# A change to a kernel

A Trainium2 kernel in raw Bass. Each change is traced through the code before it is run; then its result is given, and at the end why.

## The inputs

From the reference program:

~~~python
D_MODEL = 1024
BATCH = 1
SEQ = 256
DEPTH = 1
HEAD_DIM = 64
DSA_GROUPS = ((128, 1), (512, 4), (2048, 16))
DSA_HEADS_PER_GROUP = 4
DSA_HEADS = DSA_HEADS_PER_GROUP * len(DSA_GROUPS)
MOBA_HEADS = 8
MOBA_BLOCK = 256
MOBA_TOPK = 3
MOBA_Q_CHUNK = 64
D_FF = ((8 * D_MODEL // 3 + 127) // 128) * 128
DSA_WIDTH = DSA_HEADS * HEAD_DIM
MOBA_WIDTH = MOBA_HEADS * HEAD_DIM
DSA_OUT = DSA_HEADS_PER_GROUP * HEAD_DIM
IN_WIDTH = 3 * DSA_WIDTH + 3 * MOBA_WIDTH + 2 * D_MODEL
EPS = 1e-6
NEG = -1e30
f32 = jnp.float32
DEPTH_2 = 2
N_Q_A = 16
N_KV_A = 2
GROUP_A = N_Q_A // N_KV_A
WINDOW = 128
BLOCK = 128
N_H_B = 16
ROT_DIM = HEAD_DIM // 4
ROPE_THETA = 500000.0
D_FF_2 = -(-8 * D_MODEL // (3 * 256)) * 256
N_MIXERS = 2
N_A = (DEPTH_2 + 1) // 2
N_B = DEPTH_2 // 2
QKV_A = (N_Q_A + 2 * N_KV_A) * HEAD_DIM
QKV_B = 3 * N_H_B * HEAD_DIM
_drawn_inputs = setup_inputs
def setup_inputs(seed=0):
    out = dict(first_inputs(seed))
    for name, value in second_inputs(seed + 1).items():
        if name != "x":
            out[name + "_2"] = value
    return out
def setup_inputs(seed=0):
    import zlib
    import numpy as np
    out = dict(_drawn_inputs(seed))
    spreads = {}
    factors = {'norm_ffn1': 5.695,
     'norm_mix': 6.612,
     'norm_ffn2': 7.26,
     'norm_final': 2.768,
     'ada_b_2': 3.764,
     'norm1_g_2': 4.204,
     'q_norm_a_2': 8.0,
     'k_norm_a_2': 8.0,
     'sinks_a_2': 32.297,
     'norm2_g_2': 6.08}
    for name, (base, spread) in spreads.items():
        noise = np.random.default_rng([zlib.crc32(name.encode()), seed]).standard_normal(out[name].shape)
        drawn = base * np.exp(spread * noise) if base else spread * noise
        out[name] = __import__('jax').numpy.asarray(drawn.astype(out[name].dtype))
    for name, factor in factors.items():
        out[name] = (out[name] * factor).astype(out[name].dtype)
    return out
~~~

## The kernel

This version passes the check below. Parts that the changes do not touch are left out, as marked.

~~~python
import itertools
from contextlib import ExitStack
import numpy as np
import concourse.bass as bass
from concourse import mybir
ACT = mybir.ActivationFunctionType
ALU = mybir.AluOpType
AX = mybir.AxisListType
F32 = mybir.dt.float32
F32R = mybir.dt.float32r
I32 = mybir.dt.int32
P = 128
D = 1024
S = 256
KT = D // P
FF = 2816
NJ = FF // P
HD = 64
# ... lines 19 to 23 left out
NW = 8
LEAD = NW - 2
FIRST = 2
TAIL = 5
# ... lines 28 to 41 left out
def spread(units, ada, start=13, end=8):
# ... lines 43 to 80 left out
COPIED_BY_ACT = (1, 3, 5, 8, 10, 12, 14)
NEXT_NORM = {0: 1, 1: 3, 2: 5}
# ... lines 83 to 90 left out
        self.sem, self.step, self.n, self.at, self.counted = sem, step, 0, {}, False
    def tick(self, *events):
        self.n += self.step
        for event in events:
            event = event if isinstance(event, tuple) else (event,)
            assert self.at.get(event, self.n) == self.n, event
            self.at[event] = self.n
        self.at[()] = self.n
        return self.sem, self.step
    def of(self, *event):
        return self.sem, self.at[event] if self.counted else self.at.get(event, 1)
# ... lines 102 to 106 left out
    def wait_ge(self, sem, value):
        if self.seen.get(id(sem), 0) < value:
            self.seen[id(sem)] = value
            self.e.wait_ge(sem, value)
# ... lines 111 to 113 left out
def program(nc: bass.Bass, io, out):
    ctx = ExitStack()
    sb = lambda name, shape, dt=F32: ctx.enter_context(nc.sbuf_tensor(name, shape, dt))
# ... lines 117 to 120 left out
    res = [sb(f"res{t}", [P, D]) for t in range(2)]
    xn = [sb(f"xn{t}", [P, D]) for t in range(2)]
    X2 = sb("x2", [P, KT, 2, S], F32R)
    XH, XL = X2[:, :, 0, :], X2[:, :, 1, :]
    HH, HL = sb("hh", [P, KT, S], F32R), sb("hl", [P, KT, S], F32R)
# ... lines 126 to 128 left out
    ident = sb("ident", [P, P])
# ... lines 130 to 133 left out
    ARENA = 7160
    arena = sb("arena", [P, ARENA + 5896])
    PS = ctx.enter_context(nc.psum_tensor("ps", [P, 8 * 512], F32))
    AR = lambda off, n: arena[:, off:off + n]
    VEC = [AR(ARENA + D * i, D) for i in range(5)]
    bank = lambda b, n=512, off=0: PS[:, 512 * b + off:512 * b + off + n]
    halves = lambda x: [x[:, 0:512], x[:, 512:1024]]
    RES, XN = [halves(res[t]) for t in range(2)], [halves(xn[t]) for t in range(2)]
# ... lines 142 to 152 left out
    rstd = [col(3) for _ in range(2)]
# ... lines 154 to 157 left out
    q_scale, k_scale = small_pair[:, 0:1], small_pair[:, 1:2]
    neg_sink = col(16)
# ... lines 160 to 181 left out
    QT = [AR(S * i, S) for i in range(KT)]
    QK = [AR(2304 + 1152 * t, 1152) for t in range(2)]
    SV = [AR(4608 + P * t, P) for t in range(2)]
# ... lines 185 to 196 stand in the diff
    ksp = [AR(4096 + 768 * i, 768) for i in range(2)]
    kat = AR(5632, 768)
    kab = [xn[i][:, 0:768] for i in range(2)]
    unseen, below = AR(6400, P), AR(6528, P)
    sh, sl = (x[:, 5:8, :].rearrange("p f c -> p (f c)") for x in (HH, HL))
# ... lines 202 to 210 left out
    def pair_width(k):
        kind, hp, t = M_PAIRS[k]
        return M_GROUPS[kind] * P * (t + 1)
# ... lines 214 to 219 stand in the diff
    raw_place = {u: i for i, u in enumerate(units)}
    n_groups = -(-len(units) // GROUP)
    mixer_at, second_at, window_at = (raw_place[u] // GROUP for u in (("tq", "v1", 0), ("tm", "gu1", 0), ("tq", "qkv2", 0)))
# ... lines 223 to 227 left out
    place = {}
    def final_rows(q, t):
        return FINAL[t] if q == 3 else XN[t]
# ... lines 231 to 241 left out
    formed = signal("formed")
    w_hi, w_lo = signal("w_hi"), signal("w_lo")
    x_hi, x_lo = signal("x_hi"), signal("x_lo")
    ada = signal("ada")
    acted = signal("acted")
    vec = signal("vec")
    pooled = signal("pooled")
    def raw(u):
        i = raw_place[u]
        g, at = i // GROUP, i % GROUP
# ... lines 252 to 261 left out
    def mm(e, o, a, b, start, stop):
        return e.matmul(o, a, b, start=start, stop=stop)
# ... lines 264 to 355 left out
    def tensor(pe):
        e = pe.e
        evicted = {b: [] for b in range(8)}
        taken = [0]
        def claim(b):
            for s in evicted[b]:
                pe.wait_ge(*s)
            evicted[b] = None
        def take(tag):
            n = taken[0]
            assert weights[n] == tag, (weights[n], tag)
            taken[0] += 1
            return n
# ... lines 369 to 402 left out
        def x_side(q):
            return lambda k, t: (XH[:, k, P * t:P * t + P], XL[:, k, P * t:P * t + P],
                                 x_hi.of("x", q, t, k // 4), x_lo.of("x", q, t, k // 4))
# ... lines 406 to 419 left out
        def transposed(src, ready, b, *event):
            claim(b)
            place[event] = b
            pe.wait_ge(*ready)
            for i in range(4):
                x = e.transpose(bank(b, P, P * i), src[:, P * i:P * i + P], ident[:])
            x.then_inc(*formed.tick(event))
        def phase(tags, side, ks, head, tail, name, turn, evictions, first=True, base=0, before_last=None, mid=None,
                  prelude=None):
# ... lines 429 to 452 left out
        def move(q, t, turn):
            for half in range(2):
                b = next(turn)
                transposed(final_rows(q, t)[half], vec.of("out", q, t, half), b, "x", q, t, half)
                evicted[b] = [x_lo.of("x", q, t, half)]
        def boundary(q, turn):
            def mid(x):
                if x == 2:
                    move(q, 0, turn)
            return mid
        def residual(q):
            return lambda t, c: vec.of("sum" if q in (1, 2, 3) else "gated", q, t, c)
# ... lines 465 to 499 left out
        def mixer(q):
# ... lines 501 to 530 left out
            def pair_values(j):
# ... lines 532 to 538 left out
                for x in range(n_v):
                    g, kt = x // (t + 1), x % (t + 1)
# ... lines 541 to 548 left out
            for k in range(len(M_PAIRS) + 2):
                if k < len(M_PAIRS):
# ... lines 551 to 555 left out
                    for g in range(M_GROUPS[kind]):
# ... lines 557 to 560 left out
                        for half in range(2):
                            at, rows = pair_scores(k, half) + w * g, slice(HD * half, HD * half + HD)
# ... lines 563 to 586 left out
            def upward(name, m):
                kt, t0 = (2, 0) if name == "a" else (4, 2)
# ... lines 589 to 597 left out
                for k in range(kt):
                    at = P * (kt * (m % per) + k)
                    pe.wait_ge(*x_hi.of("y", t0 + k))
                    pe.wait_ge(*x_lo.of("y", t0 + k))
# ... lines 602 to 604 left out
                z.then_inc(*formed.tick(("up", name, m), *([("used", n)] if m % per == per - 1 else [])))
# ... lines 606 to 610 left out
            merged_side = lambda k, t: (XH[:, k, P * t:P * t + P], XL[:, k, P * t:P * t + P],
                                        x_hi.of("merged", k), x_lo.of("merged", k))
# ... lines 613 to 622 stand in the diff
                    pe.wait_ge(*w_hi.of(n))
                    pe.wait_ge(*w_lo.of(n))
                    for kk in range(4):
                        k, cs = 4 * h + kk, slice(256 * kk, 256 * kk + 256)
                        xh, xl, hi, lo = x_side(q)(k, t)
                        pe.wait_ge(*hi)
                        mm(e, bank(b, 256), xh, WH[:, n % NW, cs], k == 0, False)
                        mm(e, bank(b, 256), xh, WL[:, n % NW, cs], False, False)
                        pe.wait_ge(*lo)
                        i = mm(e, bank(b, 256), xl, WH[:, n % NW, cs], False, k == KT - 1)
# ... lines 633 to 647 stand in the diff
                for i in range(4):
# ... lines 649 to 725 stand in the diff
                  lambda t, c: vec.of("v3", t) if c else acted.of("v3", t), before_last=lambda: move(q, 1, turn))
            y_side = lambda k, t: ((HH if k < 5 else XH)[:, k % 5, P * t:P * t + P], (HL if k < 5 else XL)[:, k % 5, P * t:P * t + P],
                                   x_hi.of("yk", k), x_lo.of("yk", k))
# ... lines 729 to 732 left out
            def outward(k, t):
                n = take(("tm", "wo_b", k)) if t else N["tm", "wo_b", k]
                for c in range(2):
                    token_major(n, y_side, k, t, c, k == 0, False, 0, *([("used", n)] if (t, c) == (0, 1) else []))
            def scores(p):
# ... lines 738 to 743 left out
                rows = [slice(HD * h, HD * h + HD) for h in range(2)]
# ... lines 745 to 760 left out
            def values(p):
                claim(4)
                pe.wait_ge(*vec.of("v3", 1))
                pe.wait_ge(*acted.of("weigh", p))
                for h in range(2):
                    mm(e, bank(4)[HD * h:HD * h + HD, 0:256], KV[0][:, P * p + HD * h:P * p + HD * h + HD],
                       kat[:, 384 * h:384 * h + 256], True, False)
                for h in range(2):
                    x = mm(e, bank(4)[HD * h:HD * h + HD, P:256], KV[1][:, P * p + HD * h:P * p + HD * h + HD],
                           kat[:, 384 * h + 256:384 * h + 384], False, True)
                x.then_inc(*formed.tick(("values", "k", p)))
                evicted[4] = [x_lo.of("yk", p)]
# ... lines 773 to 797 left out
            ks = list(range(KT - TAIL, KT))
            phase([("tm", "wo_b", k) for k in ks], y_side, ks, 0, TAIL, "wo_b", turn, residual(6), first=False,
                  mid=boundary(6, turn))
        turn = itertools.cycle([4, 5, 6, 7])
# ... lines 802 to 811 left out
    def vector(dv):
# ... lines 813 to 830 left out
        def low_to(n):
            while split[0] < len(units) and (units[split[0]][0] == "ada" or N[units[split[0]]] <= n):
                u = units[split[0]]
                if u[0] == "ada":
                    condition(u[1], u[2])
                else:
                    low_half(N[u])
                split[0] += 1
        def at(n, limit=None):
            low_to(n + LEAD - 1 if limit is None else limit)
        def x_low(q, t):
            for half in range(2):
                dv.wait_ge(*x_hi.of("x", q, t, half))
                ps = bank(place["x", q, t, half]).rearrange("p (f c) -> p f c", f=4)
                cut = lambda x: x[:, 4 * half:4 * half + 4, P * t:P * t + P]
                e.tensor_tensor(cut(XL), ps, cut(XH).bitcast(F32), ALU.subtract).then_inc(*x_lo.tick(("x", q, t, half)))
# ... lines 847 to 850 left out
                e.scalar_tensor_tensor(r, b, FACTOR[q], r, ALU.mult, ALU.add).then_inc(*vec.tick(("sum", q, t, c)))
# ... lines 852 to 859 left out
                e.tensor_tensor(RES[t][c], RES[t][c], XN[t][c], ALU.add).then_inc(*vec.tick(("sum", q, t, c)))
# ... lines 861 to 869 left out
                e.scalar_tensor_tensor(x, r, 32.0, GAIN[slot][c], ALU.mult, ALU.mult).then_inc(*vec.tick(("gained", q, t, c)))
# ... lines 871 to 912 left out
        def boundary(q, name, n):
            for c in range(2):
                residual(q, 0, c, name)
                gained(q, 0, c)
            mean_square(q, 0)
            normalised(q, 0)
            residual(q, 1, 0, name)
            x_low(q, 0)
            gained(q, 1, 0)
            residual(q, 1, 1, name)
            gained(q, 1, 1)
            mean_square(q, 1)
            normalised(q, 1, (n + 4, n + 5))
# ... lines 926 to 946 left out
                e.tensor_tensor(xn[t][:, 0:512], wide[t], bank(5 + 2 * t), ALU.mult).then_inc(*vec.tick(("rows", i, t)))
# ... lines 948 to 953 left out
                        e.tensor_tensor(cut(HL), bank(place["rows", i, t]).rearrange("p (f c) -> p f c", f=4),
                                        cut(HH).bitcast(F32), ALU.subtract).then_inc(*x_lo.tick(("h4", i, t)))
# ... lines 956 to 980 left out
                    e.tensor_tensor(BOTH, gain_sb[:, 1, :], VEC[0], ALU.mult).then_inc(*vec.tick(("both",)))
# ... lines 982 to 985 left out
        def angles():
# ... lines 987 to 1020 left out
            mid = nearest(near, 2.0 ** -9)
# ... lines 1022 to 1027 left out
            low = scaled(turns, -c0[2])
            for k, c in ((mid, c9[2]), (far, c20[2]), (turns, -c0[1]), (mid, c9[1]), (far, c20[1])):
                low = add_product(tmp(), k, c, low)
# ... lines 1031 to 1036 left out
            e.tensor_scalar(both_angles[:, 16:32], both_angles[:, 0:16], 0.5, None, ALU.mult).then_inc(*vec.tick(("angles",)))
            dv.wait_ge(*acted.of("sines"))
            square = tmp()
            step(e.tensor_tensor(square, sines[:, 16:32], sines[:, 16:32], ALU.mult))
            view = trig.rearrange("p (t x f) -> p t x f", t=2, x=2)
            step(e.tensor_scalar(view[:, :, 0, :], square.rearrange("p (t f) -> p t f", t=2), -2.0, 1.0, ALU.mult, ALU.add))
            e.tensor_copy(view[:, :, 1, :], sines[:, 0:16].rearrange("p (t f) -> p t f", t=2)).then_inc(*vec.tick(("trig",)))
# ... lines 1044 to 1052 stand in the diff
            x_low(q, 1)
            for k in range(3, KT):
                at(N["tm", "v1", k])
# ... lines 1056 to 1061 left out
            def y_low(tile_):
                dv.wait_ge(*x_hi.of("y", tile_))
                e.tensor_tensor(HL[:, tile_, :], bank(4, S), HH[:, tile_, :].bitcast(F32), ALU.subtract).then_inc(
                    *x_lo.tick(("y", tile_)))
            for k in range(len(M_PAIRS) + 2):
                if k < len(M_PAIRS):
# ... lines 1068 to 1070 left out
                    for half in range(2):
# ... lines 1072 to 1074 left out
                        else:
                            i_tab, off = 4 + h // 3, 384 * (h % 3)
# ... lines 1077 to 1109 left out
            for m in range(KT):
                for name in "ab":
# ... lines 1112 to 1115 left out
                    dv.wait_ge(*formed.of("p tiles", "m", len(M_PAIRS) - 1, 0))
                    if m > 1:
                        dv.wait_ge(*x_lo.of("merged", m - 2))
                    e.tensor_tensor(MTMP[m % 2][name == "b"], bank(place["up", name, m], S), gate_at[2 * m + (name == "b")],
                                    ALU.mult).then_inc(*vec.tick(("up", name, m)))
                if m:
                    merge_low(m - 1)
            merge_low(KT - 1)
# ... lines 1124 to 1131 stand in the diff
                e.tensor_reduce(ss[:, cols], heads(squares), axis=AX.X, op=ALU.add).then_inc(*vec.tick(("head sum", t, h0)))
                dv.wait_ge(*vec.of("head sum", t, h0))
                e.tensor_scalar(ss[:, cols], ss[:, cols], float(HD * EPS), None, ALU.add).then_inc(*vec.tick(("head ss", t, h0)))
            def turned_heads(t, h0, n, src, with_turn):
                cols = slice(18 * t + h0, 18 * t + h0 + n)
                dst = heads(QK[t][:, HD * h0:HD * (h0 + n)])
                dv.wait_ge(*pooled.of("head power", t, h0))
                e.tensor_tensor(dst, heads(src), rs[:, cols].unsqueeze(2).to_broadcast([P, n, HD]), ALU.mult).then_inc(
# ... lines 1140 to 1145 left out
                dv.wait_ge(*vec.of("head", t, h0))
                for i, x in enumerate((x1, x2, x2, x1)):
                    p = e.tensor_tensor(parts[i], x, TURN[t][:, i, h0:h0 + n, :], ALU.mult)
                p.then_inc(*vec.tick(("turning", t, h0)))
                dv.wait_ge(*vec.of("turning", t, h0))
# ... lines 1151 to 1172 stand in the diff
                    dv.wait_ge(*formed.of("scores", "w", i))
                    dv.wait_ge(*window_in.of())
                    dv.wait_ge(*pooled.of("sinks"))
                    if i > 3:
                        dv.wait_ge(*formed.of("p tiles", "w", i - 4))
# ... lines 1178 to 1222 stand in the diff
        def stick(q):
            n = N["tm", "v3", 0]
            low_to(n + TAIL - 1)
            x_low(q, 1)
# ... lines 1227 to 1231 left out
            def masked(p):
                dv.wait_ge(*formed.of("scores", "k", p))
                dv.wait_ge(*pooled.of("unseen"))
                v = score_pair(p).rearrange("p h (b c) -> p h b c", b=4)[:, :, 0:3:2, :]
                e.tensor_tensor(v, v, unseen.unsqueeze(1).unsqueeze(1).to_broadcast([P, 2, 2, P]), ALU.add).then_inc(
# ... lines 1237 to 1246 left out
            def y_low(m):
                lo, hi = ((HL, HH) if m < 5 else (XL, XH))
                dv.wait_ge(*x_hi.of("yk", m))
                e.tensor_tensor(lo[:, m % 5, :], bank(4, 256), hi[:, m % 5, :].bitcast(F32), ALU.subtract).then_inc(
                    *x_lo.tick(("yk", m)))
# ... lines 1252 to 1291 left out
        for t in range(2):
            for c in range(2):
# ... lines 1294 to 1296 left out
                for where in range(0, 512, cols):
                    cut = lambda x: x[:, where:where + cols]
# ... lines 1299 to 1303 left out
    def scalar(ac):
        e = ac.e
        done = [0]
        def high_to(n):
            while done[0] <= min(n, len(weights) - 1):
                m = done[0]
                src, there = raw(weights[m])
                ac.wait_ge(*there)
                if m >= NW:
                    ac.wait_ge(*formed.of("used", m - NW))
                e.activation(WH[:, m % NW, :], src, ACT.Copy).then_inc(*w_hi.tick(m))
                done[0] += 1
        def at(n, limit=None):
            high_to(n + LEAD if limit is None else limit)
        def x_high(q, t):
            for half in range(2):
                ac.wait_ge(*formed.of("x", q, t, half))
                e.activation(XH[:, 4 * half:4 * half + 4, P * t:P * t + P],
                             bank(place["x", q, t, half]).rearrange("p (f c) -> p f c", f=4), ACT.Copy).then_inc(
                    *x_hi.tick(("x", q, t, half)))
# ... lines 1324 to 1337 left out
        def boundary(q, n):
            square(q, 0, 0)
            square(q, 0, 1)
            x_high(q, 0)
            square(q, 1, 0)
            high_to(n + 4)
            square(q, 1, 1)
            high_to(n + 5)
# ... lines 1346 to 1399 left out
        def mixer(q):
# ... lines 1401 to 1413 left out
            def projection(name, m):
                at(N["fm", name, m])
                ac.wait_ge(*formed.of("fm", name, m))
                if name[0] == "g":
                    i = 2 * m + (name == "gb")
                    ac.wait_ge(*(formed.of("scores", "m", 3) if i < 12 else formed.of("values", "m", 3)))
                    dst, factor = gate_at[i], 1.0
                else:
                    dst, factor = tile[name, m], -0.125 if name[0] == "q" else 1.0
# ... lines 1423 to 1426 left out
            def y_high(tile_, j):
                ac.wait_ge(*formed.of("values", "m", j))
                e.activation(HH[:, tile_, :], bank(4, S), ACT.Copy).then_inc(*x_hi.tick(("y", tile_)))
# ... lines 1430 to 1464 left out
            def merge_high(m):
                ac.wait_ge(*pooled.of("up sum", m))
                e.activation(XH[:, m, :], MTMP[m % 2][0], ACT.Copy).then_inc(*x_hi.tick(("merged", m)))
# ... lines 1468 to 1479 left out
            merge_high(KT - 1)
            n = ending([("tm", "w_out", k) for k in range(KT)], TAIL)
# ... lines 1482 to 1530 stand in the diff
                    for h in range(2):
                        stat, d = 16 * t + 2 * m + h, SSC[i % 4][:, w * h:w * h + w]
                        ac.wait_ge(*vec.of("low", "w", i, h))
# ... lines 1534 to 1562 stand in the diff
        def stick(q):
            n = N["tm", "v3", 0]
            ac.wait_ge(*pooled.of("below"))
            e.activation(tri[:], below, ACT.Copy).then_inc(*acted.tick(("tri",)))
# ... lines 1567 to 1570 left out
            for t in range(2):
                ac.wait_ge(*formed.of("v3", t, 0))
                e.activation(KV[t][:, 0:512], bank(2 * t), ACT.Copy).then_inc(*acted.tick(("v3", t)))
            e.preload_act_table_set("natural_log_exp_and_others")
            def projection(name, m):
# ... lines 1576 to 1579 left out
                e.activation(kqk[m % 4][name == "k3"], bank(place["fm", name, m], S), ACT.Copy,
                             scale=0.125 if name == "q3" else 1.0).then_inc(*acted.tick((name, m)))
# ... lines 1582 to 1600 left out
            def y_high(m):
                hi = HH if m < 5 else XH
                ac.wait_ge(*formed.of("values", "k", m))
                e.activation(hi[:, m % 5, :], bank(4, 256), ACT.Copy).then_inc(*x_hi.tick(("yk", m)))
# ... lines 1605 to 1638 left out
    def gpsimd(po):
        e = po.e
        def power(q, t):
# ... lines 1642 to 1652 left out
                e.tensor_tensor(rstd[t][:, 0:1], msq[t], mhalf[:, 0:1], ALU.pow).then_inc(*pooled.tick(("power", q, t)))
# ... lines 1654 to 1657 left out
            e.tensor_tensor(RES[t][0], RES[t][0], XN[t][0], ALU.add).then_inc(*pooled.tick(("sum", q, t, 0)))
# ... lines 1659 to 1678 left out
        e.tensor_scalar(neg_sink, neg_sink, -1.0, None, ALU.mult).then_inc(*pooled.tick(("sinks",)))
        po.wait_ge(*vec.of("trig"))
# ... lines 1681 to 1687 left out
        for t in range(2):
            for c in range(2):
                po.wait_ge(*vec.of("sum", 3, t, c))
                po.wait_ge(*acted.of("final gain"))
# ... lines 1692 to 1699 stand in the diff
            e.tensor_tensor(rs[:, cols], ss[:, cols], mhalf[:, 0:n], ALU.pow).then_inc(*pooled.tick(("head power", t, h0)))
        def turned_heads(h0):
            dst = heads(QK[1][:, HD * h0:HD * (h0 + 8)])
            x1, x2 = dst[:, :, 0:8], dst[:, :, 8:16]
            parts = [t_[:, 0:64].rearrange("p (h f) -> p h f", f=8) for t_ in turn_tmp]
            po.wait_ge(*vec.of("turned", 0, 8))
            po.wait_ge(*vec.of("head", 1, h0))
            if h0:
                po.wait_ge(*pooled.of("turned", 1, 0))
# ... lines 1709 to 1711 left out
            po.wait_ge(*pooled.of("turning", h0))
            e.tensor_tensor(x1, parts[0], parts[1], ALU.subtract)
            e.tensor_tensor(x2, parts[2], parts[3], ALU.add).then_inc(*pooled.tick(("turned", 1, h0)))
        head_power(0, 16, 2)
        head_power(1, 16, 2)
# ... lines 1717 to 1724 stand in the diff
                gated_sum(q, t)
                power(q, t)
        e.memset(unseen, 0.0).then_inc(*pooled.tick(("unseen zero",)))
        po.wait_ge(*pooled.of("unseen zero"))
# ... lines 1729 to 1731 left out
        po.wait_ge(*pooled.of("below one"))
# ... lines 1733 to 1761 left out
def lay_out(inputs):
    a = {k: np.asarray(v) for k, v in inputs.items()}
    w_in = a["w_in"][0]
    heads = [i + 8 * b for i in range(8) for b in range(2)]
# ... lines 1766 to 1843 left out
~~~

## The check

Each version is built for the chip and then run in the instruction-level simulator with its race detector on. The run must end, and the outputs must be finite and agree with the reference within bounds. A version can fail by a data race, a semaphore race, a deadlock, NaN or inf, wrong values, a read of memory that it has not written, or a refusal by the build. The simulator fills memory that was never written with NaN and refuses most reads of bytes that still belong to an earlier tile.

## Change 1, to the kernel above

~~~diff
--- before.py
+++ after.py
@@ -185,12 +185,11 @@
     TURN = [AR(ROT + 576 * t, 576).rearrange("p (i h f) -> p i h f", i=4, h=18) for t in range(2)]
     turn_tmp = [AR(6016 + 64 * i, 64) for i in range(4)]
     mask = AR(6272, S)
-    KB = AR(6528, 2 * S)
-    keys = KB.rearrange("p (h c) -> p h c", h=2)
+    keys = AR(6528, S)
     SSC = halves(VEC[0]) + halves(VEC[1])
     SPT = XN[0] + halves(QK[0][:, 0:1024])
     neg_w, total_w, inverse_w, extra_w = (stats[:, 32 * i:32 * i + 32] for i in range(4))
-    y_at = {(0, 0): XN[1][0], (0, 1): XN[1][1], (1, 0): QK[1][:, 0:512], (1, 1): QK[1][:, 512:1024]}
+    spread_out = AR(ARENA + 5 * D, 512)
     heads = lambda x: x.rearrange("p (h d) -> p h d", d=HD)
     KV = [AR(D * t, D) for t in range(2)]
     kqk = [[AR(2048 + 512 * i + 256 * j, 256) for j in range(2)] for i in range(4)]
@@ -214,6 +213,9 @@
     def pair_head(k, g, half):
         kind, hp, t = M_PAIRS[k]
         return 4 * g + 2 * hp + half
+    def window_scores(i, h):
+        return bank(4 + h, P * (i // 8 + 1), 256 * (i % 2))
+    Y_BANK = (7, 2, 3, 7)
     units = unit_list()
     weights = [u for u in units if u[0] != "ada"]
     N = {u: n for n, u in enumerate(weights)}
@@ -613,10 +615,11 @@
             phase([("tm", "w_out", k) for k in range(KT)], merged_side, list(range(KT)), 0, TAIL, "w_out", turn, residual(2),
                   mid=boundary(2, turn))
         def sliding(q):
-            turn = itertools.cycle([4, 5, 6, 7])
-            pair = []
+            pair = [take(("tq", "qkv2", i)) for i in range(2)]
+            for k in range(KT):
+                take(("tm", "qkv2", k))
             def quarter(t):
-                b = next(turn)
+                b = 4 + t
                 claim(b)
                 place["quarter", q, t] = b
                 for h, n in enumerate(pair):
@@ -633,15 +636,29 @@
                     if h or t:
                         i.then_inc(*formed.tick(*([("quarter", q, t)] if h else []), *([("used", n)] if t else [])))
                 evicted[b] = [acted.of("kv", t), vec.of("head", t, 16)]
-            def turn_k(t):
-                b = next(turn)
+            def queries(k, t, c):
+                n = N["tm", "qkv2", k]
+                events = ([("qkv2", t, c)] if k == KT - 1 else []) + ([("used", n)] if (t, c) == (1, 1) else [])
+                token_major(n, x_side(q), k, t, c, k == 0, k == KT - 1, 0, *events)
+                if k == KT - 1:
+                    evicted[2 * t + c] = [vec.of("head", t, 8 * c)]
+            y_side = lambda k, t: (HH[:, k, P * t:P * t + P], HL[:, k, P * t:P * t + P],
+                                   x_hi.of("yw", t, k // 4), x_lo.of("yw", t, k // 4))
+            def outward(k, t, c):
+                n = N["tm", "wo_a", k]
+                events = ([("wo_a", t, c)] if k == KT - 1 else []) + ([("used", n)] if (t, c) == (1, 1) else [])
+                token_major(n, y_side, k, t, c, k == 0, k == KT - 1, 0, *events)
+                if k == KT - 1:
+                    evicted[2 * t + c] = [residual(4)(t, c)]
+            def turn_k():
+                b = 7
                 claim(b)
-                place["turn k", t] = b
-                pe.wait_ge(*vec.of("turned", t, 16))
-                e.transpose(bank(b, P), QK[t][:, 1024:1152], ident[:]).then_inc(*formed.tick(("turn k", t)))
-                evicted[b] = [acted.of("k", t, 1)]
-            def turn_q(t, c):
-                b = next(turn)
+                for t in range(2):
+                    pe.wait_ge(*vec.of("turned", t, 16))
+                    z = e.transpose(bank(b, P, P * t), QK[t][:, 1024:1152], ident[:])
+                z.then_inc(*formed.tick(("turn k",)))
+                evicted[b] = [acted.of("k")]
+            def turn_q(t, c, b):
                 claim(b)
                 place["turn q", t, c] = b
                 pe.wait_ge(*(pooled if t else vec).of("turned", t, 8 * c))
@@ -649,77 +666,94 @@
                     z = e.transpose(bank(b, P, P * i), QK[t][:, 512 * c + P * i:512 * c + P * i + P], ident[:])
                 z.then_inc(*formed.tick(("turn q", t, c)))
                 evicted[b] = [acted.of("q", t, c)]
-            def y_turn(t, x, b=None):
-                b = next(turn) if b is None else b
-                transposed(y_at[t, x], vec.of("y", "w", t, x), b, "y turn", t, x)
-                evicted[b] = [x_lo.of("yw", t, x)]
-            def attention(i):
-                nonlocal turn
+            def scores(i):
+                t, m = i // 8, i % 8
+                pe.wait_ge(*acted.of("q", t, m // 4))
+                pe.wait_ge(*acted.of("k"))
+                if i > 1:
+                    pe.wait_ge(*vec.of("low", "w", i - 2, 1))
+                else:
+                    claim(4)
+                    claim(5)
+                for h in range(2):
+                    rows = slice(HD * h, HD * h + HD)
+                    z = mm(e, window_scores(i, h), QT[m][rows, P * t:P * t + P], keys[rows, 0:P * (t + 1)], True, True)
+                z.then_inc(*formed.tick(("scores", "w", i)))
+                evicted[4] = evicted[5] = [vec.of("low", "w", i, 1)]
+            def p_tiles(i):
+                claim(6)
+                pe.wait_ge(*acted.of("p", "w", i, 1))
+                for y in range(0, 2 * P * (i // 8 + 1), P):
+                    z = e.transpose(bank(6, P, y), SSC[i % 4][:, y:y + P], ident[:])
+                z.then_inc(*formed.tick(("p tiles", "w", i)))
+                evicted[6] = [(acted if i in COPIED_BY_ACT else vec).of("pt", "w", i)]
+            def values(i):
+                t, m = i // 8, i % 8
+                b = Y_BANK[i // 4]
+                if m % 4 == 0:
+                    claim(b)
+                pe.wait_ge(*(acted if i in COPIED_BY_ACT else vec).of("pt", "w", i))
+                for kt in range(t + 1):
+                    for h in range(2):
+                        at = P * ((t + 1) * h + kt)
+                        z = mm(e, bank(b, P, P * (m % 4))[HD * h:HD * h + HD, :], SV[kt][:, HD * h:HD * h + HD],
+                               SPT[i % 4][:, at:at + P], kt == 0, kt == t)
+                z.then_inc(*formed.tick(("values", "w", i)))
+                evicted[b] = [vec.of("y", "w", i // 4)]
+            def spread_sums(g, b):
+                claim(b)
+                place["spread", g] = b
+                pe.wait_ge(*vec.of("inverse", "w", g))
+                for j in range(4):
+                    z = e.transpose(bank(b, P, P * j), spread_out[:, P * j:P * j + P], ident[:])
+                z.then_inc(*formed.tick(("spread", g)))
+                evicted[b] = [acted.of("spread", g)]
+            quarter(0)
+            for k in range(4):
+                for c in range(2):
+                    queries(k, 0, c)
+            for half in range(2):
+                transposed(final_rows(q, 1)[half], vec.of("out", q, 1, half), 6 + half, "x", q, 1, half)
+                evicted[6 + half] = [x_lo.of("x", q, 1, half)]
+            quarter(1)
+            for ks in ((4, 5), (6, 7)):
+                for c in range(2):
+                    for k in ks:
+                        queries(k, 0, c)
+            for k in range(4):
+                for c in range(2):
+                    queries(k, 1, c)
+            turn_k()
+            turn_q(0, 0, 6)
+            for k in range(KT):
+                take(("tm", "wo_a", k))
+            for i in range(19):
                 if i < 16:
-                    t, m = i // 8, i % 8
-                    w = P * (t + 1)
-                    if i == 2:
-                        turn_q(0, 1)
-                    if i == 8:
-                        turn = itertools.cycle([2, 3])
-                    claim(i % 2)
-                    pe.wait_ge(*acted.of("q", t, m // 4))
-                    pe.wait_ge(*acted.of("k", 1, 1))
-                    mm(e, bank(i % 2, 2 * w), QT[m][:, P * t:P * t + P], KB if t else keys[:, :, 0:P], True, True).then_inc(
-                        *formed.tick(("scores", "w", i)))
-                    evicted[i % 2] = [vec.of("low", "w", i, 1)]
-                if i == 7:
-                    turn_q(1, 0)
-                    turn_q(1, 1)
-                if i == 9:
-                    y_turn(0, 0, 4)
-                if i == 13:
-                    y_turn(0, 1, 5)
-                if i == 16:
-                    y_turn(1, 0, 4)
-                j = i - 2
-                if 0 <= j < 16:
-                    t, m = j // 8, j % 8
-                    b = next(turn)
-                    claim(b)
-                    place["p tiles", "w", j] = b
-                    pe.wait_ge(*acted.of("p", "w", j, 1))
-                    for y in range(0, 2 * P * (t + 1), P):
-                        z = e.transpose(bank(b, P, y), SSC[j % 4][:, y:y + P], ident[:])
-                    z.then_inc(*formed.tick(("p tiles", "w", j)))
-                    evicted[b] = [(acted if j in COPIED_BY_ACT else vec).of("pt", "w", j)]
-                j = i - 3
-                if 0 <= j < 16:
-                    t, m = j // 8, j % 8
-                    pe.wait_ge(*(acted if j in COPIED_BY_ACT else vec).of("pt", "w", j))
-                    b, at = 4 + 2 * t + m // 4, HD * (2 * m % 8)
-                    if m % 4 == 0:
-                        claim(b)
-                    for x in range(2 * (t + 1)):
-                        h, kt = x // (t + 1), x % (t + 1)
-                        z = mm(e, bank(b, HD, at + HD * h), SPT[j % 4][:, P * x:P * x + P], SV[kt][:, HD * h:HD * h + HD],
-                               kt == 0, kt == t)
-                    z.then_inc(*formed.tick(("values", "w", j)))
-                    if m % 4 == 3:
-                        evicted[b] = [vec.of("y", "w", t, m // 4)]
-            def middle(x):
-                if x == 0:
-                    turn_k(0)
-                    turn_k(1)
-                    turn_q(0, 0)
-                if x in (2, 4):
-                    attention(x // 2 - 1)
-            pair += [take(("tq", "qkv2", i)) for i in range(2)]
-            phase([("tm", "qkv2", k) for k in range(KT)], x_side(q), list(range(KT)), 3, 5, "qkv2", turn,
-                  lambda t, c: vec.of("head", t, 8 * c), before_last=lambda: move(q, 1, turn), mid=middle, prelude=quarter)
-            turn = itertools.cycle([6, 7])
-            for i in range(2, 19):
-                attention(i)
-            turn = itertools.cycle([4, 5, 6, 7])
-            y_side = lambda k, t: (HH[:, k, P * t:P * t + P], HL[:, k, P * t:P * t + P],
-                                   x_hi.of("yw", t, k // 4), x_lo.of("yw", t, k // 4))
-            phase([("tm", "wo_a", k) for k in range(KT)], y_side, list(range(KT)), KT - TAIL, TAIL, "wo_a", turn, residual(4),
-                  before_last=lambda: y_turn(1, 1), mid=boundary(4, turn))
+                    scores(i)
+                if i in (2, 7, 11):
+                    turn_q(*{2: (0, 1, 7), 7: (1, 0, 0), 11: (1, 1, 7)}[i])
+                if 2 <= i < 18:
+                    p_tiles(i - 2)
+                if i in (6, 10, 14, 18):
+                    spread_sums(i // 4 - 1, {6: 1, 10: 7, 14: 2, 18: 6}[i])
+                if i > 2:
+                    values(i - 3)
+                if i < 8:
+                    queries(4 + i % 4, 1, i // 4)
+                elif i < 12:
+                    for k in (2 * (i % 2), 2 * (i % 2) + 1):
+                        outward(k, 0, (i - 8) // 2)
+                elif i < 16:
+                    outward(i - 8, 0, 0)
+                else:
+                    for k in {16: (4, 5), 17: (6,), 18: (7,)}[i]:
+                        outward(k, 0, 1)
+            for ks in (range(4), range(4, KT)):
+                for c in range(2):
+                    for k in ks:
+                        if (k, c) == (6, 1):
+                            move(4, 0, itertools.cycle([4, 5]))
+                        outward(k, 1, c)
         def stick(q):
             turn = itertools.cycle([4, 5, 6, 7])
             phase([("tm", "v3", k) for k in range(KT)], x_side(q), list(range(KT)), TAIL, 0, "v3", turn,
@@ -1044,9 +1078,6 @@
         def inverse_of(total, inverse, *event):
             e.reciprocal(inverse, total).then_inc(*vec.tick(event))
             dv.wait_ge(*vec.of(*event))
-        def weighted(b, off, n, dst, inverse, *event):
-            e.tensor_tensor(dst.rearrange("p (h d) -> p h d", h=n), bank(b, n * HD, off).rearrange("p (h d) -> p h d", h=n),
-                            inverse.unsqueeze(2).to_broadcast([P, n, HD]), ALU.mult).then_inc(*vec.tick(event))
         def mixer(q):
             n = N["tq", "v1", 0]
             at(n + 1)
@@ -1124,8 +1155,7 @@
             n = ending([("tm", "w_out", k) for k in range(KT)], TAIL)
             boundary(2, "w_out", n)
         def sliding(q):
-            at(N["tq", "qkv2", 1])
-            x_low(q, 1)
+            n = N["tq", "qkv2", 0]
             def scales(t, h0, n, squares):
                 cols = slice(18 * t + h0, 18 * t + h0 + n)
                 dv.wait_ge(*acted.of("head square", t, h0))
@@ -1151,22 +1181,33 @@
                 e.tensor_tensor(x1, parts[0], parts[1], ALU.subtract)
                 e.tensor_tensor(x2, parts[2], parts[3], ALU.add).then_inc(*vec.tick(("turned", t, h0)))
                 dv.wait_ge(*vec.of("turned", t, h0))
-            for t in range(2):
+            def keys_turned(t):
                 scales(t, 16, 2, QK[t][:, 1024:1152])
                 turned_heads(t, 16, 2, bank(place["quarter", 3, t], P), True)
-            n = N["tm", "qkv2", KT - 1]
-            at(n, n - TAIL + NW)
+            low_to(n + 6)
+            x_low(q, 1)
+            low_to(n + 7)
+            keys_turned(0)
+            low_to(n + 9)
+            keys_turned(1)
             scales(0, 0, 8, XN[0][0])
             scales(0, 8, 8, XN[0][1])
             turned_heads(0, 0, 8, bank(0), True)
-            scales(1, 0, 8, XN[1][0])
             turned_heads(0, 8, 8, bank(1), True)
-            def y_low(t, x):
+            n = N["tm", "wo_a", 0]
+            def y_low(g):
+                t, x = g // 2, g % 2
                 dv.wait_ge(*x_hi.of("yw", t, x))
                 cut = lambda z: z[:, 4 * x:4 * x + 4, P * t:P * t + P]
-                e.tensor_tensor(cut(HL), bank(place["y turn", t, x]).rearrange("p (f c) -> p f c", f=4), cut(HH).bitcast(F32),
+                e.tensor_tensor(cut(HL), spread_out.rearrange("p (f c) -> p f c", f=4), cut(HH).bitcast(F32),
                                 ALU.subtract).then_inc(*x_lo.tick(("yw", t, x)))
+            def weighted(g):
+                dv.wait_ge(*formed.of("values", "w", 4 * g + 3))
+                dv.wait_ge(*acted.of("spread", g))
+                e.tensor_tensor(spread_out, spread_out, bank(Y_BANK[g]), ALU.mult).then_inc(*vec.tick(("y", "w", g)))
             for i in range(19):
+                if i in (7, 11, 15):
+                    weighted(i // 4 - 1)
                 if i < 16:
                     t, m = i // 8, i % 8
                     w = P * (t + 1)
@@ -1178,45 +1219,43 @@
                     for h in range(2):
                         stat = 16 * t + 2 * m + h
                         e.tensor_tensor_reduce(
-                            out=SSC[i % 4][:, w * h:w * h + w], in0=bank(i % 2, w, w * h), in1=mask if t else mask[:, P:2 * P],
+                            out=SSC[i % 4][:, w * h:w * h + w], in0=window_scores(i, h), in1=mask if t else mask[:, P:2 * P],
                             scale=1.0, scalar=neg_sink[:, 2 * m + h:2 * m + h + 1], op0=ALU.add, op1=ALU.min,
                             accum_out=neg_w[:, stat:stat + 1]).then_inc(*vec.tick(("low", "w", i, h)))
                 if i - 1 in (3, 7, 11, 15):
-                    t, x = (i - 1) // 8, (i - 1) % 8 // 4
-                    c = slice(16 * t + 8 * x, 16 * t + 8 * x + 8)
+                    c = slice(8 * (i // 4 - 1), 8 * (i // 4 - 1) + 8)
                     dv.wait_ge(*vec.of("low", "w", i - 1, 1))
-                    e.tensor_tensor(extra_w[:, c], neg_w[:, c], neg_sink[:, 8 * x:8 * x + 8], ALU.subtract).then_inc(
-                        *vec.tick(("sink", t, x)))
-                if i in (10, 14, 17):
-                    y_low(*{10: (0, 0), 14: (0, 1), 17: (1, 0)}[i])
-                if i == 3:
-                    scales(1, 8, 8, XN[1][1])
-                if i == 4:
-                    turned_heads(1, 0, 8, bank(2), False)
-                if i == 5:
-                    turned_heads(1, 8, 8, bank(3), False)
-                if i in (8, 10, 12):
-                    low_to(n + i // 2)
+                    e.tensor_tensor(extra_w[:, c], neg_w[:, c], neg_sink[:, c.start % 16:c.start % 16 + 8], ALU.subtract).then_inc(
+                        *vec.tick(("sink", i // 4 - 1)))
                 j = i - 2
                 if 0 <= j < 16 and j not in COPIED_BY_ACT:
                     dv.wait_ge(*formed.of("p tiles", "w", j))
-                    dv.wait_ge(*(formed.of("values", "w", j - 4) if j > 3 else formed.of("qkv2", 1, 1)))
+                    if j > 3:
+                        dv.wait_ge(*formed.of("values", "w", j - 4))
                     w = 2 * P * (j // 8 + 1)
-                    e.tensor_copy(SPT[j % 4][:, 0:w], bank(place["p tiles", "w", j], w)).then_inc(*vec.tick(("pt", "w", j)))
-                j = i - 3
-                if j in (3, 7, 11, 15):
-                    t, x = j // 8, j % 8 // 4
-                    c = slice(16 * t + 8 * x, 16 * t + 8 * x + 8)
-                    dv.wait_ge(*formed.of("values", "w", j))
-                    dv.wait_ge(*acted.of("sink", t, x))
-                    e.tensor_tensor(total_w[:, c], total_w[:, c], extra_w[:, c], ALU.add).then_inc(*vec.tick(("total", t, x)))
-                    dv.wait_ge(*vec.of("total", t, x))
-                    inverse_of(total_w[:, c], inverse_w[:, c], "inverse", "w", t, x)
-                    dv.wait_ge(*formed.of("turn q", 1, 1))
-                    weighted(4 + 2 * t + x, 0, 8, y_at[t, x], inverse_w[:, c], "y", "w", t, x)
-            n = N["tm", "wo_a", 0]
-            at(n + 2, n + 2)
-            y_low(1, 1)
+                    e.tensor_copy(SPT[j % 4][:, 0:w], bank(6, w)).then_inc(*vec.tick(("pt", "w", j)))
+                if i in (5, 9, 13, 17):
+                    g = i // 4 - 1
+                    c = slice(8 * g, 8 * g + 8)
+                    dv.wait_ge(*acted.of("sink", g))
+                    dv.wait_ge(*acted.of("p", "w", 4 * g + 3, 1))
+                    e.tensor_tensor(total_w[:, c], total_w[:, c], extra_w[:, c], ALU.add).then_inc(*vec.tick(("total", g)))
+                    dv.wait_ge(*vec.of("total", g))
+                    inverse_of(total_w[:, c], inverse_w[:, c], "inverse sum", "w", g)
+                    if g:
+                        dv.wait_ge(*x_lo.of("yw", (g - 1) // 2, (g - 1) % 2))
+                    e.tensor_copy(heads(spread_out), inverse_w[:, c].unsqueeze(2).to_broadcast([P, 8, HD])).then_inc(
+                        *vec.tick(("inverse", "w", g)))
+                if i in (7, 11, 15):
+                    y_low(i // 4 - 1)
+                if i in (4, 8):
+                    scales(1, 2 * i - 8, 8, XN[1][i // 4 - 1])
+                if i in (5, 9):
+                    turned_heads(1, 2 * i - 10, 8, bank(2 + i // 8), False)
+                if i in (1, 2, 3, 6, 8, 10, 11, 12):
+                    low_to(n + (1, 2, 3, 6, 8, 10, 11, 12).index(i))
+            weighted(3)
+            y_low(3)
             n = N["tm", "wo_a", KT - 1]
             at(n, n - TAIL + NW)
             boundary(4, "wo_a", n)
@@ -1482,49 +1521,47 @@
             boundary(2, n)
         def sliding(q):
             n = N["tq", "qkv2", 0]
-            high_to(n + 1 + LEAD)
+            high_to(n + 7)
             def square_q(t, c):
                 ac.wait_ge(*formed.of("qkv2", t, c))
+                ac.wait_ge(*acted.of("res", t, c))
                 e.activation(XN[t][c], bank(2 * t + c), ACT.Square).then_inc(*acted.tick(("head square", t, 8 * c)))
-            for t in range(2):
-                if t:
-                    x_high(q, 1)
-                    for z in range(2):
-                        for c in range(2):
-                            ac.wait_ge(*pooled.of("power", 3, z))
-                            ac.wait_ge(*vec.of("gained", 3, z, c))
-                            e.activation(RES[z][c], XN[z][c], ACT.Copy, scale=rstd[z][:, 0:1]).then_inc(*acted.tick(("res", z, c)))
+            def keys_values(t):
                 ac.wait_ge(*formed.of("quarter", q, t))
                 b = place["quarter", q, t]
                 e.activation(SV[t], bank(b, P, P), ACT.Copy).then_inc(*acted.tick(("kv", t)))
                 e.activation(QK[t][:, 1024:1152], bank(b, P), ACT.Square).then_inc(*acted.tick(("head square", t, 16)))
+            keys_values(0)
+            x_high(q, 1)
+            keys_values(1)
             e.preload_act_table_set("natural_log_exp_and_others")
-            n = N["tm", "qkv2", KT - 1]
-            high_to(n - TAIL + NW)
+            high_to(n + 9)
+            for t in range(2):
+                for c in range(2):
+                    ac.wait_ge(*pooled.of("power", 3, t))
+                    ac.wait_ge(*vec.of("gained", 3, t, c))
+                    e.activation(RES[t][c], XN[t][c], ACT.Copy, scale=rstd[t][:, 0:1]).then_inc(*acted.tick(("res", t, c)))
             square_q(0, 0)
             square_q(0, 1)
-            square_q(1, 0)
-            ac.wait_ge(*pooled.of("zero keys"))
-            for t in range(2):
-                for h in range(2):
-                    rows = slice(HD * h, HD * h + HD)
-                    ac.wait_ge(*formed.of("turn k", t))
-                    e.activation(keys[rows, h, P * t:P * t + P], bank(place["turn k", t], P)[rows, :], ACT.Copy,
-                                 scale=k_scale[rows, :]).then_inc(*acted.tick(("k", t, h)))
+            n = N["tm", "wo_a", 0]
+            high_to(n + 1)
+            ac.wait_ge(*formed.of("turn k"))
+            e.activation(keys, bank(7, S), ACT.Copy, scale=k_scale).then_inc(*acted.tick(("k",)))
             def q_turned(t, c):
                 ac.wait_ge(*formed.of("turn q", t, c))
                 e.activation(AR(4 * S * c, 4 * S).rearrange("p (f c) -> p f c", f=4)[:, :, P * t:P * t + P],
                              bank(place["turn q", t, c]).rearrange("p (f c) -> p f c", f=4), ACT.Copy, scale=q_scale).then_inc(
                     *acted.tick(("q", t, c)))
-            def y_high(t, x):
-                ac.wait_ge(*formed.of("y turn", t, x))
-                e.activation(HH[:, 4 * x:4 * x + 4, P * t:P * t + P],
-                             bank(place["y turn", t, x]).rearrange("p (f c) -> p f c", f=4), ACT.Copy).then_inc(
-                    *x_hi.tick(("yw", t, x)))
+            def y_high(g):
+                t, x = g // 2, g % 2
+                ac.wait_ge(*vec.of("y", "w", g))
+                e.activation(HH[:, 4 * x:4 * x + 4, P * t:P * t + P], spread_out.rearrange("p (f c) -> p f c", f=4),
+                             ACT.Copy).then_inc(*x_hi.tick(("yw", t, x)))
+            def sums_spread(g):
+                ac.wait_ge(*formed.of("spread", g))
+                e.activation(spread_out, bank(place["spread", g]), ACT.Copy).then_inc(*acted.tick(("spread", g)))
             q_turned(0, 0)
-            for i in range(17):
-                if i == 2:
-                    q_turned(0, 1)
+            for i in range(19):
                 if i < 16:
                     t, m = i // 8, i % 8
                     w = P * (t + 1)
@@ -1534,29 +1571,27 @@
                         e.activation(d, d, ACT.Exp, bias=neg_w[:, stat:stat + 1], scale=-1.0,
                                      accum_out=total_w[:, stat:stat + 1]).then_inc(*acted.tick(("p", "w", i, h)))
                 if i - 1 in (3, 7, 11, 15):
-                    t, x = (i - 1) // 8, (i - 1) % 8 // 4
-                    c = slice(16 * t + 8 * x, 16 * t + 8 * x + 8)
-                    ac.wait_ge(*vec.of("sink", t, x))
-                    e.activation(extra_w[:, c], extra_w[:, c], ACT.Exp).then_inc(*acted.tick(("sink", t, x)))
-                if i == 0:
-                    high_to(n + 4)
-                if i == 2:
-                    square_q(1, 1)
-                if i == 7:
-                    q_turned(1, 0)
-                    q_turned(1, 1)
-                if i in (8, 10, 12):
-                    high_to(n + 1 + i // 2)
-                if i in (9, 13, 16):
-                    y_high(*{9: (0, 0), 13: (0, 1), 16: (1, 0)}[i])
+                    c = slice(8 * (i // 4 - 1), 8 * (i // 4 - 1) + 8)
+                    ac.wait_ge(*vec.of("sink", i // 4 - 1))
+                    e.activation(extra_w[:, c], extra_w[:, c], ACT.Exp).then_inc(*acted.tick(("sink", i // 4 - 1)))
+                if i in (2, 7, 11):
+                    q_turned(*{2: (0, 1), 7: (1, 0), 11: (1, 1)}[i])
                 j = i - 2
                 if j in COPIED_BY_ACT:
                     w = 2 * P * (j // 8 + 1)
                     ac.wait_ge(*formed.of("p tiles", "w", j))
-                    ac.wait_ge(*(formed.of("values", "w", j - 4) if j > 3 else formed.of("qkv2", 1, 1)))
-                    e.activation(SPT[j % 4][:, 0:w], bank(place["p tiles", "w", j], w), ACT.Copy).then_inc(
-                        *acted.tick(("pt", "w", j)))
-            y_high(1, 1)
+                    if j > 3:
+                        ac.wait_ge(*formed.of("values", "w", j - 4))
+                    e.activation(SPT[j % 4][:, 0:w], bank(6, w), ACT.Copy).then_inc(*acted.tick(("pt", "w", j)))
+                if i in (6, 10, 14, 18):
+                    sums_spread(i // 4 - 1)
+                if i in (7, 11, 15):
+                    y_high(i // 4 - 1)
+                if i in (4, 8):
+                    square_q(1, i // 4 - 1)
+                if i in (0, 1, 6, 8, 9, 10):
+                    high_to(n + 2 + (0, 1, 6, 8, 9, 10).index(i))
+            y_high(3)
             n = N["tm", "wo_a", KT - 1]
             at(n, n - TAIL + NW)
             boundary(4, n)
@@ -1692,8 +1727,6 @@
                 po.wait_ge(*formed.of("rows", 1, t))
                 e.tensor_tensor(XN[t][c], RES[t][c], GAIN[1][c], ALU.mult).then_inc(*pooled.tick(("product", t, c)))
             power(3, t)
-        po.wait_ge(*formed.of("d1", 1, 1))
-        e.memset(KB, 0.0).then_inc(*pooled.tick(("zero keys",)))
         def head_power(t, h0, n):
             cols = slice(18 * t + h0, 18 * t + h0 + n)
             po.wait_ge(*vec.of("head ss", t, h0))
@@ -1717,8 +1750,8 @@
         head_power(0, 0, 8)
         head_power(0, 8, 8)
         head_power(1, 0, 8)
+        turned_heads(0)
         head_power(1, 8, 8)
-        turned_heads(0)
         turned_heads(8)
         for q in (4, 5):
             for t in range(2):
~~~

### Trace

1. Hunks in order.
- Layout: `keys` is now [P,256] at 6528. `KB` and `y_at` go. `spread_out` is new at arena 7160+5120=12280..12792.
- `window_scores` uses banks 4+h, offset 256·(i%2). `Y_BANK = (7,2,3,7)`.
- Tensor `sliding`: both `tq` and all eight `tm qkv2` units are taken first. Quarters go to banks 4 and 5, turn k to 7, P tiles to 6. New: `values`, `spread_sums`, interleaved `queries` and `outward`.
- Vector: `weighted(g)` and `y_low(g)` work on `spread_out`, with new `low_to` points.
- Scalar: the RES copies move, one key copy remains, `sums_spread` is new, and the `high_to` points change.
- GpSimd: the `KB` memset and its `d1` wait go. `turned_heads(0)` moves ahead of `head_power(1,8,8)`.

2. Space. The arena holds 7160+5896=13056 columns, so `spread_out` fits at 12792. No printed line places anything else at 12280; part of the layout is left out. `keys` covers 6528..6784 and is written whole by the copy from `bank(7,S)`, so the memset is not needed.

3. Weight ring at the start, n0=N[tq,0], NW=8.
- tm k is n0+2+k and wo_a k is n=n0+10+k.
- `high_to(n0+7)` needs only "used" of units below n0.
- `high_to(n0+9)` needs used n0 and n0+1, ticked in `quarter(1)`. That needs `x_hi("x",q,1)`, which ACT issues earlier.
- DVE `low_to(n0+7)` follows `x_low(q,1)`, with w_hi n0+7 already issued.
- `high_to(n+1)` needs used tm0 and tm1 from `queries(k,1,1)`, which run before `turn_k`. No cycle appears.

4. Ring in the loop.
- tm4..7 are used at PE iterations 4..7.
- ACT at i=0 and i=1 loads n+2 and n+3, needing tm2 and tm3, both ticked before the loop.
- At i=6, n+4 needs tm4 (PE 4). At i=8, 9, 10, n+5..n+7 need PE 5, 6, 7.
- PE first uses wo_a4 at i=12 and wo_a7 at i=15. DVE lows n+0..n+7 end at i=12, each after the matching high.

5. Banks 0..3.
- Bank 0: `turn_q(1,0,0)` at i=7 claims after `head(0,0)`. `outward(0,0,0)` at i=8 follows `acted q(1,0)`, provided `token_major` claims on start; that line is left out.
- Bank 1: spread 0 at i=6, then `outward(0,0,1)` at i=10.
- Bank 2: the query sum ends at PE i=3. values(4) at i=7 claims after `head(1,0)` (DVE i=5). Spread 2 at i=14 claims after `y w 1` (DVE i=11).
- Bank 3: the sum ends at i=7. values(8) at i=11 claims after `head(1,8)` (DVE i=9).
- The second-half `outward` finds `acted spread 2` and `y w 2` recorded.

6. Banks 6 and 7.
- Bank 7 runs turn k, turn q(0,1) at i=2, values 0..3, spread 1 at i=10 after `y w 0`, turn q(1,1) at i=11 after `spread 1`, then values 12 at i=15 after `q(1,1)`. Each has a claim and a recorded eviction.
- `turn_q(1,1)` needs pooled `turned(1,8)`. ACT squares at i=8, DVE scales at i=8, then Pool power, DVE head at i=9 and the Pool turn. None of these waits on PE 11.
- Bank 6 takes `spread_sums(3,6)` after `pt 15`.

7. Accumulation bits. In `values`, h=0 writes partitions 0-63 and h=1 writes 64-127. The Trainium skill, PSUM — Partial Sum Buffer, limits a start's clearing to the quadrants written, so the two groups are independent. Each group ends before the next m starts. `outward` groups in banks 0 and 1 see no foreign start while open: the transposes into them come at i=7 and i=6, before those groups begin.

8. Score banks. Do PE writes meet DVE reads in banks 4 and 5?
- `scores(i)` waits only on `vec.of("low","w",i-2,1)`.
- It writes bank 4 and bank 5 at column 256·(i%2), all 128 partitions, one bank per row tile.
- DVE reduce i-1 reads `window_scores(i-1,h)`: the same two banks, the other column half, after `formed scores i-1`.
- In the old code `claim(i % 2)` gave alternate banks. Here neighbouring trips share both banks.

9. The trips by hand.
- i=0: PE claims 4 and 5 and writes columns 0..128. It then records `evicted[4]=evicted[5]=[low 0,1]` and runs `queries(4,1,0)`.
- i=1: the `else` branch claims again and waits on low(0,1), so this trip is ordered.
- i=2: it waits on low(0,1) only and writes columns 0..128. Between `scores(1)` and `scores(2)` PE runs only `queries(5,1,0)`. Its printed waits are x and weight events. Those weights were split before DVE's loop, and `low_to(n)` at DVE i=1 concerns wo_a. Nothing puts low(1,0) or low(1,1), which read columns 256..384 of banks 4 and 5, before this write.
- i=3: earlier PE waits include `p_tiles(0)`, needing ACT p(0,1) and hence low(0,1). `turn_q(0,1)` waits on a DVE event from before the loop. So scores(3) is unordered with low(2).
- Middle, i=9: `p_tiles(6)` at i=8 implies low(6). `outward` needs `x_lo yw(0,0)`, DVE i=7, which implies low(7) but not low(8).
- Last, i=15: it waits on low(13), and low(14) is open.

The PSUM page states that a TensorE write and a VectorE read in the same bank and quadrant collide even at disjoint columns, and that guarding must be by bank. The bytes differ, but the bank conflict is unordered on most trips, starting at i=2.

10. `spread_out` chain.
- DVE broadcast copy at i=5, then PE transposes waiting on `inverse`.
- ACT overwrites after `formed spread`, DVE `weighted` runs after `acted spread`, and ACT `y_high` after `y w`.
- DVE `y_low` follows `x_hi`, and the next copy waits on `x_lo` of g-1.
- Layout: columns 128j hold heads 2j and 2j+1. The transpose puts them on partitions 0-63 and 64-127, matching the `values` rows.
- `weighted` has one PSUM input, which is legal.

11. Removed wait on `qkv2(1,1)` for the SPT copies.
- SPT[0..1]=XN[0] are overwritten at j=0,1. The last readers are the DVE `scales(0,·)` calls.
- DVE's j=0 copy follows its own `head sum` wait.
- ACT's j=1 copy follows `p tiles 1` and low(1), which lie later on DVE.
- SPT[2..3]=QK[0]: `turn_q(0,1)` precedes `p tiles 2` on PE, so its tick is covered.
- SPT[0] is rewritten at j=4 after values 0.

12. The other moved accesses.
- `square_q` now waits on `acted res`, which orders the XN overwrite after the RES copy.
- PE's x transposes read `final_rows(3,·)=FINAL`, not XN.
- `acted kv` reaches `values` through ACT's later `k` and `p` ticks.
- QT[0..3], t=1 columns, are disjoint from the t=0 columns being read.
- `HH` writes have no printed reader in this phase other than `outward`, which waits per group.

13. Weighing. No wait cycle, illegal operand or layout error was found in the printed lines. The one open fault is steps 8-9: the `scores(i)` writes into banks 4 and 5 are unordered against the DVE reduce of trip i-1, first at i=2. It is a missing ordering on every schedule, though the bytes are disjoint. The check counts bank conflicts as races, so the forecast is a data race on PSUM banks 4 and 5. A pass remains possible if overlap is tracked by bytes or timing keeps the accesses apart.

Verdict before the run: it fails with a data race (chance of passing: 36 in 100).

### Result

The version failed with a data race.

~~~text
PsumBankConflict: PSUM bank conflict (core 0): DVE READ(ps) and the earlier PE WRITE(ps) both use PSUM bank 4, partitions 0-31, and nothing orders them: the earlier instruction is PE instruction #3497 and engine DVE is only synchronized with PE instructions through #3493.
Prior Instruction I-5057 :  PE Matmult out=[dt.float32@ps_set+2048:[[4096, 128], [1, 128]]] in=[dt.float32@arena_set+6528:[[13056, 64], [1, 128]], dt.float32@arena_set+512:[[13056, 64], [1, 128]]] start_tensor_calc=True stop_tensor_calc=True tile_size=(64, 128) tile_position=(0, 0) 
Current Instruction I-9904 : DVE TENSOR_TENSOR_REDUCE_ADD_MIN wait:S[sem_formed]>=296 out=[dt.float32@arena_set+7672:[[13056, 128], [1, 128]], dt.float32@small_set+262:[[656, 128], [1, 1]]] in=[dt.float32@ps_set+2304:[[4096, 128], [1, 128]], dt.float32@arena_set+6400:[[13056, 128], [1, 128]], dt.float32@small_set+552:[[656, 128], [1, 1]], 1] isa_opcode=174 verify=True op_name=TENSOR_TENSOR_REDUCE_ADD_MIN rd1_en=True subdim=0 shape=CustomDveShape.TTSS imm2=0.0 row=2 perf_max=0 stateful=False 
~~~

## Trying a fix

Steps 8 and 9 found this fault. PE #3497 is `scores(2)` writing `ps_set+2048`; the DVE reduce of trip 1 reads `ps_set+2304`, the same bank 4. The wait on `low` of `i - 2` must become `i - 1`, which `claim` already holds for both banks.

~~~diff
--- before.py
+++ after.py
@@ -671,9 +671,6 @@
                 pe.wait_ge(*acted.of("q", t, m // 4))
                 pe.wait_ge(*acted.of("k"))
-                if i > 1:
-                    pe.wait_ge(*vec.of("low", "w", i - 2, 1))
-                else:
-                    claim(4)
-                    claim(5)
+                claim(4)
+                claim(5)
                 for h in range(2):
                     rows = slice(HD * h, HD * h + HD)
~~~

Each `scores(i)` now waits for `low(i-1,1)`, so no reduce has banks 4 or 5 open. DVE reaches that event on PE work of trip i-1 or earlier: `weighted(1)` before `low(11,1)` needs the spread of PE trip 10, and `low_to` points trail matching loads. No cycle shows in printed lines. The remaining risk is a hidden fault later in the phase, such as another user of `spread_out` columns in a left-out line; passing is more likely than not. Chance of passing: 77 in 100.

The patched version passed the check.

The run confirms the cause and, in the simulator, the repair; the patched version was not run on a chip. The patch cures the fault. "Each `scores(i)` now waits for `low(i-1,1)`" is false for i=0, where the claims wait on the quarter evictions. It gives up writing one trip's scores while DVE reduces the previous trip's. The offset `256 * (i % 2)` stays, now unnecessary, and the code shows no other place to mend.

## Why change 1 failed

Two engines may not use one PSUM bank and quadrant at once, even at disjoint columns, so the order has to be kept by bank and quadrant, not by column. The rule comes from the Trainium skill, PSUM — Partial Sum Buffer. Before the change, neighbouring trips used alternate banks, and `claim(i % 2)` ordered each write after the reads of two trips earlier.

A chip could be harmed too: that page reports a collision error and wrong reads when the accesses overlap.

The trace in hindsight. Steps 8 and 9 decided it, naming banks 4 and 5 and trip i=2, which is the pair in the message.

- Step 9, "PE runs only `queries(5,1,0)`": at i=1, `4 + i % 4` = 5 and `i // 4` = 0, so this holds.

In step 8, "waits only on" is false: `scores(i)` also waits on `acted.of("q", t, m // 4)` and `acted.of("k")`. At i=8 and i=12 the "q" event comes after ACT's waits for `low(7,1)` and `low(11,1)`, so those two trips were ordered. The other trips from i=2 on were not, and the verdict stands.

One sentence of step 12 is false: `outward` is not the only printed reader of `HH` in this phase, because `y_low` also reads `cut(HH)`. That read waits on `x_hi.of("yw", t, x)`, so the slip did not touch the verdict.

Steps 2, 5 and 12 rested on left-out lines (the arena layout, the claim in `token_major`, the `HH` readers). The patched version keeps those lines and passed the check in the simulator. The doubt in step 13 about byte-level tracking is settled: the check reported bank 4, partitions 0-31, for accesses at disjoint columns.

To carry over. When a change double-buffers matmul outputs by column offset inside one PSUM bank, check that the PE write of trip i is ordered after the other engine's read of trip i-1, directly or through another event. A wait on trip i-2 alone suffices only when neighbouring trips use different banks or quadrants.
